# A change to a kernel

A Trainium2 kernel in raw Bass. Each change is traced through the code before it is run; then its result is given, and at the end why.

## The inputs

From the reference program:

~~~python
D_MODEL = 1024
BATCH = 1
SEQ = 256
DEPTH = 1
MIX_WIDTH = D_MODEL
S5_WIDTH = D_MODEL // 4
S5_GROUP_DIM = 16
S5_GROUPS = S5_WIDTH // S5_GROUP_DIM
S5_STATE = 64
SSD_INNER = MIX_WIDTH - S5_WIDTH
SSD_HEAD_DIM = 64
SSD_HEADS = SSD_INNER // SSD_HEAD_DIM
SSD_GROUPS = 4
SSD_HPG = SSD_HEADS // SSD_GROUPS
SSD_STATE = 128
SSD_CONV = 4
SSD_CHUNK = 128
SSD_CONV_DIM = SSD_INNER + 2 * SSD_GROUPS * SSD_STATE
IN_COLS = S5_WIDTH + SSD_INNER + SSD_CONV_DIM + SSD_HEADS
MEM_LEN = 256
XA_HEADS = 4
XA_HEAD_DIM = D_MODEL // XA_HEADS
D_FF = 256 * ((8 * D_MODEL // 3 + 255) // 256)
FFN_CONV = 3
NORM_EPS = 1e-6
DEPTH_2 = 2
N_MIXERS = 3
ROPE_THETA = 500000.0
BLOCK = 128
NEG_INF = -1e30
SWA_HEADS = 16
SWA_KV_HEADS = 4
SWA_HEAD_DIM = D_MODEL // SWA_HEADS
SWA_GROUP = SWA_HEADS // SWA_KV_HEADS
SWA_WINDOW = 128
SWA_ROT = SWA_HEAD_DIM // 4
RWKV_HEAD_DIM = 64
RWKV_HEADS = D_MODEL // RWKV_HEAD_DIM
RWKV_DECAY_LORA = 64
RWKV_A_LORA = 64
RWKV_GATE_LORA = 160
def setup_inputs(seed=0):
    out = dict(first_inputs(seed))
    for name, value in second_inputs(seed + 1).items():
        if name != "x":
            out[name + "_2"] = value
    return out
def setup_inputs(seed=0):
    import zlib
    import numpy as np
    out = dict(_drawn_inputs(seed))
    spreads = {}
    factors = {'s5_lambda_re': 200.0,
     's5_lambda_im': 3.067,
     's5_log_dt': 3.193,
     's5_b_re': 4.183,
     's5_b_im': 4.206,
     's5_c_re': 4.318,
     's5_c_im': 4.279,
     'ssd_conv_b': 3.603,
     'ssd_d': 4.634,
     'ssd_norm_w': 2.705,
     'xa_norm_w': 8.0,
     'mem_norm_w': 8.0,
     'ffn_norm_w': 3.228,
     'ffn_conv_b': 8.0,
     'swa_q_gain_2': 7.111,
     'swa_k_gain_2': 7.47,
     'swa_sinks_2': 8.0,
     'rwkv_w1_2': 4.171,
     'rwkv_w2_2': 4.148,
     'rwkv_lnx_b_2': 24.393,
     'ffn_conv_b_2': 3.328,
     'rwkv_lnx_w_2': 3.202}
    for name, (base, spread) in spreads.items():
        noise = np.random.default_rng([zlib.crc32(name.encode()), seed]).standard_normal(out[name].shape)
        drawn = base * np.exp(spread * noise) if base else spread * noise
        out[name] = __import__('jax').numpy.asarray(drawn.astype(out[name].dtype))
    for name, factor in factors.items():
        out[name] = (out[name] * factor).astype(out[name].dtype)
    return out
~~~

## The kernel

This version passes the check below. Parts that the changes do not touch are left out, as marked.

~~~python
import math
from contextlib import ExitStack
import concourse.bass as bass
import numpy as np
from concourse import mybir
D = 1024
T = 256
P = 128
TT = T // P
KB = D // P
S5_W, S5_TILES = 256, 8
INNER, HEADS, GROUPS = 768, 12, 4
HPG = HEADS // GROUPS
# ... lines 14 to 17 left out
SWA_H, SWA_KV, HD = 16, 4, 64
HALF_ROT = 8
# ... lines 20 to 24 left out
CHUNKS = [("w_in", 6), ("xa_k", 2), ("xa_v", 2), ("w_out", 2), ("xa_q", 2), ("xa_o", 2),
          ("up0", 11), ("down0", 6), ("qkv", 3), ("swa_o", 2), ("up1", 11), ("down1", 6),
          ("rw_r", 2), ("rw_k", 2), ("rw_v", 2), ("lora1", 1), ("lora2", 1), ("rw_o", 2),
          ("up2", 11), ("down2", 6)]
FIRST_CHUNK, _n = {}, 0
for _name, _count in CHUNKS:
    FIRST_CHUNK[_name] = _n
# ... lines 32 to 35 left out
STEPS = [(0, 0), (1, 0), (0, 1), (1, 1)]
HALVES = (0, 1)
SIDE = (slice(0, HD), slice(HD, P))
KEYS_AT = {(0, 4): (0, 0), (0, 5): (0, 1), (2, 0): (1, 0), (2, 1): (1, 1)}
def then_norm(name, first, norm):
    return [(name + "_a", first), (f"tx_{norm}_a", 2), (name + "_b", 4 - first), (f"tx_{norm}_b", 2)]
def tile_group(name, tt, c):
    first = 2 if name[:4] == "down" or name == "qkv" else 3
    if name == "rw_o":
        return (G["rw_o_c"], G["rw_o_b"])[c] if tt == 0 else G["rw_o_a"] + c
    at = (3 if name == "qkv" else 2) * tt + c
    return G[name + "_a"] + at if at < first else G[name + "_b"] + at - first
def norm_group(norm, tt):
    return G[f"tx_{norm}_" + "ab"[1 - tt if norm == "ffn2" else tt]]
def key_products(j, src, half_pair):
    half = half_pair // 2
    return [(f"ab{j}{src}{half}{pp}", 1, "pair") for pp in range(2)]
def levels_of(j, lv):
    out = []
    for h in HALVES:
# ... lines 56 to 61 stand in the diff
def core_pieces(j, lv):
    out = []
    if lv < 4:
        out += [key_products(j, 1, lv // 2 * 2)[lv % 2]]
    if j and (lv < 5 or STEPS[j - 1][1] == 0):
        out += tail_groups(j - 1, TAIL_AT[lv])
    if (j, lv) in KEYS_AT:
        out += [("bk%d%d" % KEYS_AT[j, lv], 1, "pair")]
    if lv >= 4 and j + 1 < len(STEPS):
        out += key_products(j + 1, 0, 2 * (lv - 4))
    if (j, lv) in GATE_AT:
        out += [("gate%d" % GATE_AT[j, lv], 1, "pair")]
    return out
def _groups():
# ... lines 76 to 84 left out
    for u in range(8):
        out += [(f"sw_s{u + 2}", 1, f"pair{u % 2}")] * (u < 6) + [(f"sw_t{u}", 1, "pair2")]
# ... lines 87 to 92 left out
    for j in range(len(STEPS)):
        for lv in range(LEVELS):
            out += levels_of(j, lv)
            out += core_pieces(j, lv)
        out += [(f"tf{j}{h}", 1, "pair") for h in HALVES]
    for piece in ("xs", "u1", "x2", "u2", "ys"):
        out += tail_groups(3, piece)
# ... lines 100 to 106 stand in the diff
    for name, count, *kind in _groups():
        first[name] = len(bank_of)
        for i in range(count):
            if not kind:
                banks, single = [single], (single + 1) % BANKS
            elif kind[0] == "pair":
                banks, pair = [2 * pair, 2 * pair + 1], (pair + 1) % 3
            elif kind[0] in FIXED_PAIRS:
                banks = FIXED_PAIRS[kind[0]]
# ... lines 116 to 123 left out
    return first, bank_of, earlier, read_at
G, BANK_OF, EARLIER, READ_AT = place_groups()
def chunk_last_group():
    last = {}
    def put(name, ends):
        for i, e in enumerate(ends):
            last[FIRST_CHUNK[name] + i] = e
# ... lines 131 to 134 left out
    for name, n in (("w_out", 2), ("xa_o", 2), ("swa_o", 2), ("rw_o", 2), ("qkv", 3)):
        put(name, [tile_group(name, 0 if name == "rw_o" else 1, c) for c in range(n)])
    for i in range(3):
        put(f"up{i}", [G[f"up{i}"] + 2 * c + 1 for c in range(11)])
        put(f"down{i}", [None] * 5 + [tile_group(f"down{i}", 1, 1)])
    put("lora1", [G["lora1"] + 1])
# ... lines 141 to 147 stand in the diff
        ("fcw0", 3 * FB), ("fcb0", FB), ("fcw1", 6 * FB), ("fcb1", 2 * FB),
        ("fcw2", 6 * FB), ("fcb2", 2 * FB),
        ("mu", 48), ("w0", 16), ("a0", 16), ("k_k", 8), ("k_a", 8), ("r_k", 8), ("q_col", 1), ("k_col", 1)]
# ... lines 151 to 182 left out
    for fb in range(KB):
# ... lines 184 to 229 left out
def lay_out(i):
# ... lines 231 to 234 left out
    heads = pair_order()
# ... lines 236 to 304 left out
NORMS = ["mix", "mem", "xa", "ffn0", "final", "swa", "ffn1", "rw", "ffn2"]
# ... lines 306 to 309 left out
def build(nc, io):
    ctx = ExitStack()
    with ctx:
        def sb(name, n, dt=F32):
            return ctx.enter_context(nc.sbuf_tensor(name, [P, n], dt))
        def sem(name):
            return ctx.enter_context(nc.semaphore(name))
# ... lines 317 to 333 left out
        bank = [bank_pair[i // 2][:, 512 * (i % 2):512 * (i % 2) + 512] for i in range(BANKS)]
# ... lines 335 to 350 left out
        def row(name, n, k=0):
            return rows[:, ROW[name] + k:ROW[name] + k + n]
        ident = c_("ident", P)
        psum_full = sem("psum_full")
        bank_read = [sem(f"bank{i}_read") for i in range(BANKS)]
        chunk_in = [sem(f"chunk_in{i}") for i in range(RING)]
        def bank_sem(n):
            return bank_read[BANK_OF[n]]
        def when_read(n):
            return bank_read[READ_AT[n][0]], READ_AT[n][1]
# ... lines 361 to 378 left out
        act_ready = sem("act_ready")
        qk_sums = sem("qk_sums")
        sw_max = sem("sw_max")
# ... lines 382 to 387 stand in the diff
        s5_trig = sem("s5_trig")
        xc_tanh = sem("xc_tanh")
        xc_tap = sem("xc_tap")
# ... lines 391 to 448 left out
        def b_(n, width=512):
            return bank[BANK_OF[n]][:, 0:width]
        def pair_(n):
            return bank_pair[BANK_OF[n] // 2].rearrange("p (b n) -> p b n", b=2)
        def quads_(n):
# ... lines 454 to 459 stand in the diff
            0, 2048, 2048, CONVB * T, 1536, 768, 768, 4 * 384, 1024, 768, 1024)
        uT, E, s5t, y5T, s5b, s5c, cw, yT = carve(15104, 512, 4096, 4608, 512, 512, 512, 512, 1536)
        y5g = thA
# ... lines 463 to 500 left out
        r_AR5 = [arena[:, 4096 + 4096 * d:8192 + 4096 * d].rearrange("p (k i a t) -> p k i a t", k=KB, i=TT, a=2)
# ... lines 502 to 504 left out
        r_vt = r_v.rearrange("p (t d) -> p t d", t=TT)
        r_yt = r_y.rearrange("p (t d) -> p t d", t=TT)
# ... lines 507 to 514 left out
        S = [[slot[14][:, 1024:1536], slot[14][:, 1536:2048]], [r_low, S_last[:, :]]]
        quads = lambda ap: ap.rearrange("p (b k c) -> p b k c", b=2, k=4)
        lent = ring.rearrange("p s (i n) -> p s i n", i=2)
        LA = [[lent[:, 0, 0], lent[:, 0, 1]], [slot[12], slot[13]]]
        LB = [[lent[:, 1, 0], lent[:, 1, 1]], [hflat, xflat]]
        heads = lambda ap: ap.rearrange("p (k a t) -> p k a t", k=8, a=2)
# ... lines 521 to 527 stand in the diff
        gn_sq = slot[2]
        r_oT = three(slot[3])
        ss = tiny(4 * len(NORMS))
        rstd = tiny(2 * len(NORMS))
# ... lines 532 to 550 left out
        def w(name, i=0):
            return ring[:, (FIRST_CHUNK[name] + i) % RING, :]
        block = ctx.enter_context(nc.Block())
        @block.sync
        def _(sync):
            sync.wait_ge(in_x, 16)
            for n in range(N_CHUNKS):
                if n == FIRST_CHUNK["rw_o"]:
                    sync.wait_ge(psum_full, G["ab2011"] + 1)
                    sync.dma_start(gate_w, io["wall"][FIRST_CHUNK["lora2"], :, 2 * D:4 * D]).then_inc(in_gate, 16)
# ... lines 561 to 563 left out
                if n >= RING:
                    before = n - RING
                    if n in LENT:
                        sync.wait_ge(psum_full, LENT[n] + 1)
                    elif CHUNK_LAST[before] is not None:
# ... lines 569 to 575 left out
        def _(act):
# ... lines 577 to 583 left out
            for loaded, dst, src in ((in_x, x, io["x_tok"].rearrange("p (t d) -> p t d", t=TT)),
# ... lines 585 to 588 left out
                act.dma_start(dst, src).then_inc(loaded, 16)
            def square(k, tt, c, src, junk):
                n = 4 * k + 2 * tt + c
                at = slice(512 * c, 512 * c + 512)
                A(junk[:, at], src[:, tt, at], ACT.Square, scale=1 / 32, accum_out=ss[:, n:n + 1]).then_inc(sumsq, 1)
# ... lines 594 to 633 left out
            A(uT, b_(G["u"]), ACT.Copy).then_inc(bank_sem(G["u"]), 1)
# ... lines 635 to 648 left out
            for i in range(4):
                n = G["xa_k"] + i
                act.wait_ge(psum_full, n + 1)
                A(kT[:, 2 * i:2 * i + 2, :], b3(n, 2, T), ACT.Copy).then_inc(bank_sem(n), 1)
            for i in range(4):
# ... lines 654 to 656 left out
                A(v_xa[:, tt, c * 512:c * 512 + 512], b_(n), ACT.Copy).then_inc(bank_sem(n), 1)
            for i in range(2):
                act.wait_ge(psum_full, G["cb"] + i + 1)
                A(cb[:, i * 512:i * 512 + 512], b_(G["cb"] + i), ACT.Copy).then_inc(bank_sem(G["cb"] + i), 1)
            for q in range(3):
# ... lines 662 to 664 left out
                A(out, b_(n).rearrange("p (f t c) -> p f t c", f=2, t=TT), ACT.Copy).then_inc(bank_sem(n), 1)
            act.wait_ge(psum_full, G["b_tok"] + 1)
            A(btok, b_(G["b_tok"]), ACT.Copy).then_inc(bank_sem(G["b_tok"]), 1)
# ... lines 668 to 670 left out
            for q in range(2):
                n = G["state"] + q
                act.wait_ge(psum_full, n + 1)
                A(prevT[:, 384 * q:384 * q + 384], b_(n, 384), ACT.Copy).then_inc(bank_sem(n), 1)
# ... lines 675 to 689 left out
            for i in range(4):
                n = G["xa_q"] + i
                act.wait_ge(psum_full, n + 1)
                A(qT[:, 2 * i:2 * i + 2, :], b3(n, 2, T), ACT.Copy).then_inc(bank_sem(n), 1)
# ... lines 694 to 701 left out
            for h in range(XA_H):
                n = G[f"xa_t{h}"]
                act.wait_ge(psum_full, n + 1)
                A(pT_xa[:, (h % 2) * 512:(h % 2) * 512 + 512], b_(n), ACT.Copy).then_inc(bank_sem(n), 1)
                n = G[f"xa_ov{h}"]
                act.wait_ge(psum_full, n + 1)
                A(oT[:, 2 * h:2 * h + 2, :], b3(n, 2, T), ACT.Copy).then_inc(bank_sem(n), 1)
# ... lines 709 to 766 left out
            def window_columns(u):
                n = G[f"sw_t{u}"]
                act.wait_ge(psum_full, n + 1)
                A(w_pT[:, (u % 4) * 1024:][:, :1024].rearrange("p (b n) -> p b n", b=2), pair_(n), ACT.Copy).then_inc(bank_sem(n), 1)
            def window_out(q):
                n = G[f"sw_ov{q}"]
                act.wait_ge(psum_full, n + 1)
                A(w_oT[:, 2 * q:2 * q + 2, :], b3(n, 2, T), ACT.Copy).then_inc(bank_sem(n), 1)
# ... lines 775 to 790 left out
            for i in range(4):
                n = G["rw_r"] + i
                act.wait_ge(psum_full, n + 1)
                A(r_rT3[:, 2 * i:2 * i + 2, :], b3(n, 2, T), ACT.Copy).then_inc(bank_sem(n), 1)
            for i in range(4):
                n = G["rw_k"] + i
                act.wait_ge(psum_full, n + 1)
                A(r_kT3[:, 2 * i:2 * i + 2, :], b3(n, 2, T), ACT.Copy).then_inc(rw_k_copied, 1)
                act.wait_ge(*when_read(n))
                A(three(kk_sq)[:, 2 * i:2 * i + 2, :], r_kk3[:, 2 * i:2 * i + 2, :], ACT.Square).then_inc(kk_square, 1)
            for i in range(4):
# ... lines 802 to 804 left out
                A(r_vt[:, tt, c * 512:c * 512 + 512], b_(n), ACT.Copy).then_inc(bank_sem(n), 1)
# ... lines 806 to 808 left out
            A(r_low[:, T:2 * T], b_(n)[:, T:2 * T], ACT.Copy).then_inc(bank_sem(n), 1)
# ... lines 810 to 843 left out
            def evict_pair(dst, n):
                act.wait_ge(psum_full, n + 1)
                A(dst, quads_(n), ACT.Copy).then_inc(bank_sem(n), 1)
            def level(j, lv):
                for h in HALVES:
                    evict_pair(Yb[h], G[f"yl{j}{lv}{h}"])
                    if lv:
# ... lines 851 to 865 stand in the diff
                    act.wait_ge(psum_full, n + 1)
                    A(r_oT[:, 4 * q:4 * q + 4, tt * P:(tt + 1) * P], b3(n, 4, P), ACT.Copy).then_inc(bank_sem(n), 1)
            for j in range(len(STEPS)):
                for lv in range(LEVELS):
# ... lines 870 to 872 left out
                    if (j, lv) in KEYS_AT:
# ... lines 874 to 877 left out
                        A(out, pair_(n).rearrange("p a (k c) -> p a k c", k=4), ACT.Copy).then_inc(bank_sem(n), 1)
                    if (j, lv) in GATE_AT:
# ... lines 880 to 882 left out
                        A(gate_t[:, tt * D:(tt + 1) * D].rearrange("p (b n) -> p b n", b=2), pair_(n), ACT.Copy).then_inc(bank_sem(n), 1)
                for h in HALVES:
                    evict_pair(Tf[h], G[f"tf{j}{h}"])
            for tt in (1, 0):
                act.wait_ge(y_centred, 2 - tt)
                A(gn_sq[:, tt * D:(tt + 1) * D], r_yt[:, tt, :], ACT.Square).then_inc(gn_square, 1)
                if tt == 1:
                    for piece in ("xs", "u1", "x2", "u2"):
                        tail(3, piece)
                y_columns(tt)
            for tt in (1, 0):
                squares_of_x(8, tt, "rw_o")
            ffn(2, True)
            for tt in range(TT):
                for c in range(2):
                    act.wait_ge(*when_read(tile_group("down2", tt, c)))
                    at = slice(512 * c, 512 * c + 512)
# ... lines 900 to 902 left out
        def _(pe):
# ... lines 904 to 936 left out
            def features_after_norm(k, norm, name, xT):
                wc = chunk(name)
                order = (1, 0) if norm == "ffn2" else (0, 1)
# ... lines 940 to 1081 left out
            for tt in range(TT):
                for c in range(2):
# ... lines 1084 to 1086 left out
                    for kb in range(KB):
                        src = y5T3[:, kb] if kb < 2 else yT[:, kb - 2]
# ... lines 1089 to 1298 left out
            def tile_of(j):
                d, order = STEPS[j]
                return order if d == 0 else 1 - order
            def products(j, src, half, pp):
                n = G[f"ab{j}{src}{half}{pp}"]
                free(n)
                d, tile = STEPS[j][0], tile_of(j)
                for i in range(2):
                    for s in range(2):
                        fb = 4 * half + 2 * pp + i
                        ins = mm(pair_(n)[:, s, i * 256:(i + 1) * 256],
                                 lhsT=(r_bh3, r_kh3)[src][d][SIDE[s], fb, tile * P:(tile + 1) * P],
                                 rhs=r_AR5[d][SIDE[s], fb, tile, :, :].rearrange("p a t -> p (a t)"), start=True, stop=True)
                ins.then_inc(psum_full, 1)
            def four_tiles(n, stationary, moving):
                q = quads_(n)
                for k in range(4):
                    for swap in (0, 1):
                        for r in (0, 1):
                            ins = mm(q[SIDE[r ^ swap], r, k], lhsT=stationary(r, swap, k), rhs=moving(r, swap, k),
                                     start=True, stop=True, tile_position=(HD * r, HD * (r ^ swap)))
                ins.then_inc(psum_full, 1)
            def unit(r, swap, k):
                return ident[SIDE[r], SIDE[r]]
            def blocks(ap):
                return lambda r, swap, k: ap[SIDE[r], r ^ swap, k]
            def level(j, lv):
                for h in HALVES:
# ... lines 1327 to 1330 left out
                    else:
                        for pp in range(2):
                            pe.wait_ge(*when_read(G[f"ab{j}0{h}{pp}"]))
                    L = heads(LA[STEPS[j][0]][h])
                    four_tiles(n, lambda r, swap, k: L[SIDE[r], 4 * swap + k, 0, SIDE[r ^ swap]], blocks(Tc[h]) if lv else unit)
# ... lines 1336 to 1339 left out
                for h in HALVES:
                    n = G[f"tl{j}{lv}{h}"]
                    free(n)
                    pe.wait_ge(*when_read(G[f"yl{j}{lv}{h}"]))
# ... lines 1344 to 1372 stand in the diff
                    for swap in (0, 1):
                        r, hl = e ^ swap, 4 * swap + 2 * (k % 2) + k // 2
                        ins = mm(pair_(n)[SIDE[e], swap, (hl % 4) * HD:(hl % 4 + 1) * HD], lhsT=Tf[h][SIDE[r], e, k],
# ... lines 1376 to 1409 stand in the diff
                free(n)
                for i in range(2):
                    pe.wait_ge(*when_read(G[f"bk{j}{i}"]))
                for f4 in range(4):
                    for s in range(2):
                        fb, hl = 4 * h + f4, 2 * f4 + s
                        out = b_(n)[SIDE[s], f4 * HD:(f4 + 1) * HD]
                        mm(out, lhsT=r_bk[:, (2 * fb + s) * HD:][:, :HD], rhs=Ub[h][:, hl * HD:(hl + 1) * HD],
                           start=True, stop=False, tile_position=(0, HD * s))
                        ins = mm(out, lhsT=r_bk[:, D + (2 * fb + s) * HD:][:, :HD],
                                 rhs=r_vt[:, tile, (2 * fb + s) * HD:][:, :HD], start=False, stop=True,
                                 tile_position=(0, HD * s))
                ins.then_inc(psum_full, 1)
            def tokens_of_keys(j, i):
                n, d, tile = G[f"bk{j}{i}"], STEPS[j][0], tile_of(j)
                free(n)
                for a in range(2):
                    for q in range(4):
                        ins = nc.tensor.transpose(pair_(n)[:, a, q * P:(q + 1) * P],
                                                  (r_bh3, r_kh3)[a][d][:, 4 * i + q, tile * P:(tile + 1) * P], ident)
                ins.then_inc(psum_full, 1)
            def gate(tt):
# ... lines 1432 to 1435 left out
                for c in range(2):
                    mm(pair_(n)[:, c, :], lhsT=r_sg[:, tt * P:(tt + 1) * P], rhs=gate_w[:, c * 512:][:, :512],
                       start=True, stop=False)
                    ins = mm(pair_(n)[:, c, :], lhsT=r_sg[0:32, T + tt * P:][:, :P], rhs=gate_w[0:32, D + c * 512:][:, :512],
                             start=False, stop=True)
                ins.then_inc(psum_full, 1)
            for h in HALVES:
                for pp in range(2):
                    products(0, 0, h, pp)
            for j in range(len(STEPS)):
                for lv in range(LEVELS):
# ... lines 1447 to 1461 stand in the diff
                        tokens_of_keys(*KEYS_AT[j, lv])
                    if lv >= 4 and j + 1 < len(STEPS):
                        for pp in range(2):
                            products(j + 1, 0, lv - 4, pp)
                    if (j, lv) in GATE_AT:
                        gate(GATE_AT[j, lv])
                for h in HALVES:
                    n = G[f"tf{j}{h}"]
# ... lines 1470 to 1485 stand in the diff
                    transposes(G[f"tx_y{tt}"] + q, [r_yt[:, tt, (4 * q + f) * P:][:, :P] for f in range(4)])
                for q in range(2):
                    pe.wait_ge(*when_read(G[f"tx_y{tt}"] + q))
                for c in range(2):
                    if tt == 0 and c == 1:
                        norm_transposes(8, 1, norm_group("ffn2", 1), xn)
                    tokens(tile_group("rw_o", tt, c), chunk("rw_o", c), 0, 512, r_oT, tt)
            ffn(2, 8, None)
        @block.vector
        def _(dve):
# ... lines 1496 to 1501 left out
            V = nc.vector
            tt_ = V.tensor_tensor
            ts_ = V.tensor_scalar
            stt = V.scalar_tensor_tensor
# ... lines 1506 to 1508 left out
            def normalise(k, tt, src, out):
                dve.wait_ge(rstd_ready, RSTD_AT[k, tt])
                ts_(out[:, tt, :], src[:, tt, :], rstd[:, 2 * k + tt:2 * k + tt + 1], None, ALU.mult).then_inc(normed, 1)
# ... lines 1512 to 1516 left out
            def residual(name, tt):
                for c in range(2):
                    n = tile_group(name, tt, c)
                    dve.wait_ge(psum_full, n + 1)
                    part = x[:, tt, c * 512:(c + 1) * 512]
                    tt_(part, part, b_(n), ALU.add).then_inc(bank_sem(n), 1)
# ... lines 1523 to 1538 left out
            V.memset(hT_flat[:, :], 0.0).then_inc(constants_made, 1)
# ... lines 1540 to 1599 left out
            def xc_silu(i):
                dve.wait_ge(xc_tanh, i + 1)
                part = xc[:, 2 * i:2 * i + 2, :]
# ... lines 1603 to 1658 left out
            V.tensor_copy(acs, b_(n, 48)).then_inc(bank_sem(n), 1)
# ... lines 1660 to 1688 left out
            for tt in range(TT):
# ... lines 1690 to 1704 left out
                def lmul(g):
                    dve.wait_ge(lc_exp, GROUPS * tt + g + 1)
                    part = Lc[:, g * 384:(g + 1) * 384].rearrange("p (h l) -> p h l", h=HPG)
                    dve.wait_ge(*when_read(G["cb"] + tt))
                    tt_(part, part, tiled(cb[:, tt * 512 + g * P:][:, :P], HPG), ALU.mult).then_inc(lc_ready, 1)
# ... lines 1710 to 1718 left out
                for q in range(2):
                    n = G[f"diag{tt}"] + q
                    dve.wait_ge(psum_full, n + 1)
                    part = y_t[:, tt, 384 * q:384 * (q + 1)]
                    tt_(part, part, b_(n, 384), ALU.add).then_inc(bank_sem(n), 1)
# ... lines 1724 to 1727 left out
            for q in range(2):
# ... lines 1729 to 1732 left out
                part = y_t[:, 1, 384 * q:384 * (q + 1)]
# ... lines 1734 to 1751 left out
            for h in range(XA_H):
# ... lines 1753 to 1755 left out
                for tt in range(TT):
                    part = p_xa[:, h * 512 + tt * T:][:, :T]
# ... lines 1758 to 1760 left out
            def ffn(i):
                nb_ = FB if i == 0 else 2 * FB
                shifts = [(1, 1), (2, 0)] if i == 0 else [(1, 0), (-1, 2)]
                def taps(n, acc, first_fb):
                    for m, (s, tap) in enumerate(shifts):
                        for j in range(2):
                            fb = first_fb + j
                            out = acc[:, j * T + s:(j + 1) * T] if s > 0 else acc[:, j * T:(j + 1) * T + s]
                            src = b_(n)[:, j * T:(j + 1) * T - s] if s > 0 else b_(n)[:, j * T - s:(j + 1) * T]
# ... lines 1770 to 1775 left out
                def finish(c):
# ... lines 1777 to 1782 left out
                    if i == 0:
# ... lines 1784 to 1787 left out
                        V.tensor_copy(mx[:, 0:1], mhalf).then_inc(act_ready, 1)
# ... lines 1789 to 1813 left out
            for tt in range(TT):
                for c in range(3):
                    count = 8 if c < 2 else 4
                    dve.wait_ge(*when_read(tile_group("qkv", tt, c)))
                    V.tensor_reduce(qss[:, 20 * tt + 8 * c:][:, :count], h64b(w_sq[:, c * 512:][:, :HD * count]), AX, ALU.add).then_inc(qk_sums, 1)
                dve.wait_ge(qk_sums, 3 * tt + 3)
                part = qss[:, 20 * tt:20 * tt + 20]
# ... lines 1821 to 1827 left out
                x1, x2 = qk[:, :, 0:HALF_ROT], qk[:, :, HALF_ROT:rot]
# ... lines 1829 to 1835 left out
                tt_(x2, t[2], t[3], ALU.add).then_inc(roped, 1)
# ... lines 1837 to 1852 left out
            def window_p(u):
# ... lines 1854 to 1857 left out
                for m in range(4):
                    part = w_p[:, (u % 4) * 1024 + m * T:][:, :T]
# ... lines 1860 to 1905 left out
            for q in range(4):
                n = G["kk_bc"] + q
                dve.wait_ge(psum_full, n + 1)
                part = r_kk3[:, 2 * q:2 * q + 2, :]
                tt_(part, part, b3(n, 2, T), ALU.mult).then_inc(bank_sem(n), 1)
# ... lines 1911 to 1913 left out
            def rw_prepare(d):
# ... lines 1915 to 1917 left out
                for fb in range(KB):
                    keep, src, out = c_(f"keep{d}", T), hf3[:, fb, :], xn3[:, fb, :]
                    if d:
                        keep, src, out = keep[:, ::-1], src[:, ::-1], out[:, ::-1]
# ... lines 1922 to 1953 left out
                for h in HALVES:
                    plain, swap = slice(8 * h, 8 * h + 4), slice(8 * h + 4, 8 * h + 8)
                    step(tt_(both[:, plain, 0, :], tiled_(r_kk)[:, plain], tiled_(hflat)[:, plain], ALU.mult))
                    ins = tt_(sides(both[:, swap, 0, :]), sides(tiled_(r_kk)[:, swap])[:, :, ::-1],
                              sides(tiled_(hflat)[:, swap])[:, :, ::-1], ALU.mult)
# ... lines 1959 to 1961 left out
                if d == 0:
                    V.tensor_copy(r_bon, b_(n, 32)).then_inc(bank_sem(n), 1)
# ... lines 1964 to 1967 left out
            for r in (0, 1):
                step(V.tensor_copy(id64[SIDE[r], :], ident[SIDE[r], SIDE[r]]))
# ... lines 1970 to 1972 left out
            def products(j, src, half, pp):
                d = STEPS[j][0]
                n = G[f"ab{j}{src}{half}{pp}"]
                dve.wait_ge(psum_full, n + 1)
                dst = (LA, LB)[src][d][half][:, 1024 * pp:1024 * pp + 1024].rearrange("p (s i c) -> p s i c", s=2, i=2)
                mask = masks[:, MSK_DIR * d + 256 * pp:][:, :256].unsqueeze(1).unsqueeze(1).to_broadcast([P, 2, 2, 256])
                V.copy_predicated(dst, mask, pair_(n).rearrange("p s (i c) -> p s i c", i=2)).then_inc(bank_sem(n), 1)
            def level(j, lv):
                m0 = MSK_DIR * STEPS[j][0] + 512 + HD * lv
                mask = masks[:, m0:m0 + HD].unsqueeze(1).unsqueeze(1).to_broadcast([P, 2, 4, HD])
                for h in HALVES:
                    n = G[f"tl{j}{lv}{h}"]
                    dve.wait_ge(psum_full, n + 1)
# ... lines 1986 to 2000 stand in the diff
                dve.wait_ge(e_state, d + 1)
                S4 = S[d][h].rearrange("p (k s c) -> p k s c", k=4, s=2)
                for s in range(2):
                    ins = tt_(S4[SIDE[s], :, s, :], b3(n, 4, HD)[SIDE[s]],
                              spread(r_fac[SIDE[s], 8 * d + 4 * h:8 * d + 4 * h + 4], HD), ALU.mult)
                ins.then_inc(bank_sem(n), 1)
            def bonus_terms(tt):
                at = slice(tt * D, (tt + 1) * D)
                gate_, bonus_ = gate_t[:, at], bonus_t[:, at]
                h16 = lambda ap: ap.rearrange("p (h c) -> p h c", c=HD)
                for h in HALVES:
                    dve.wait_ge(*when_read(G[f"ss1{h}"]))
                dve.wait_ge(*when_read(G["bonus1"]))
                do(tt_(h16(bonus_), h16(r_vt[:, tt, :]), spread(r_bon[:, 16 * tt:16 * tt + 16], HD), ALU.mult))
                dve.wait_ge(in_lnx, 32)
                do(tt_(bonus_, bonus_, lnx[:, D:2 * D], ALU.add))
                dve.wait_ge(*when_read(G[f"gate{tt}"]))
                step(tt_(bonus_, bonus_, gate_, ALU.mult))
                step(tt_(gate_, gate_, lnx[:, 0:D], ALU.mult))
# ... lines 2020 to 2027 stand in the diff
                sum_, mean, var = gn_s[:, part], gn_m[:, part], gn_q[:, part]
                do(V.tensor_reduce(sum_, y16, AX, ALU.add))
                do(ts_(mean, sum_, 1 / HD, None, ALU.mult))
# ... lines 2031 to 2034 left out
                do(V.tensor_reduce(var, gn_sq[:, at].rearrange("p (h c) -> p h c", c=HD), AX, ALU.add))
# ... lines 2036 to 2039 left out
                do(tt_(r_yt[:, tt, :], r_yt[:, tt, :], gate_t[:, at], ALU.mult))
                tt_(r_yt[:, tt, :], r_yt[:, tt, :], bonus_t[:, at], ALU.add).then_inc(y_normalised, 1)
            dve.wait_ge(abkr_ready, 2)
            for d in range(2):
                for h in HALVES:
                    step(V.memset(S[d][h], 0.0))
            settle()
            dve.wait_ge(lent_zero, 2)
            for h in HALVES:
                for pp in range(2):
                    products(0, 0, h, pp)
            for j in range(len(STEPS)):
                for lv in range(LEVELS):
                    level(j, lv)
                    if lv < 4:
# ... lines 2055 to 2063 stand in the diff
                        if lv == 4 and j == 0:
                            dve.wait_ge(kept_zero, 2)
                        for pp in range(2):
# ... lines 2067 to 2074 stand in the diff
            for tt in range(TT):
                residual("down2", tt)
        @block.gpsimd
        def _(pool):
# ... lines 2079 to 2088 left out
            def inverse_root(out, src, n, count, eps, name):
                do(g.tensor_scalar(src, src, 1 / count, eps, ALU.mult, ALU.add))
                g.tensor_tensor(out, src, mhalf[0:src.shape[0]].to_broadcast([src.shape[0], n]), ALU.pow).then_inc(name, 1)
            def rms(k, tt):
                pool.wait_ge(sumsq, SUMSQ_AT[k, tt])
                n = 4 * k + 2 * tt
                do(g.tensor_scalar(ss[:, n:n + 1], ss[:, n:n + 1], EPS, ss[:, n + 1:n + 2], ALU.add, ALU.add))
                g.tensor_tensor(rstd[:, 2 * k + tt:][:, :1], ss[:, n:n + 1], mhalf, ALU.pow).then_inc(rstd_ready, 1)
# ... lines 2097 to 2132 left out
            for j in range(S5_TILES):
                pool.wait_ge(s5_scanned, j + 1)
                src = sgs[j % 2]
# ... lines 2136 to 2185 left out
~~~

## The check

Each version is built for the chip and then run in the instruction-level simulator with its race detector on. The run must end, and the outputs must be finite and agree with the reference within bounds. A version can fail by a data race, a semaphore race, a deadlock, NaN or inf, wrong values, a read of memory that it has not written, or a refusal by the build. The simulator fills memory that was never written with NaN and refuses most reads of bytes that still belong to an earlier tile. The race detector takes semaphore waits and drains, with what follows from them, as order. Queue order serves between TensorE's matmuls and transposes, except in the row-tile case below; on another engine it does not order a compute instruction's write after an earlier compute instruction's read, whatever the distance. It also counts as data races, when nothing orders them, two engines on one PSUM bank and 32-partition quadrant, reads included; two matmuls from different row tiles of one tiling mode into one bank and quadrant; and two Pool instructions in which different Q7 cores both read or both write the same 16 partitions, the cores being counted from each operand's start partition. A wait on an engine's compute instruction covers its earlier compute instructions. Most reads of SBUF or PSUM bytes last written under another tensor's name are refused, padding included.

## Change 1, to the kernel above

~~~diff
--- before.py
+++ after.py
@@ -56,6 +56,8 @@
         out += [(f"yl{j}{lv}{h}", 1, "pair")] + [(f"tt{j}{lv}{h}", 1, "pair")] * (lv > 0)
     return out + [(f"tl{j}{lv}{h}", 1, "pair") for h in HALVES]
 def tail_groups(j, piece):
+    if piece in ("xs", "x2", "ys"):
+        return [(f"{piece}{j}", 1, "pair3")]
     return [(f"{piece}{j}{h}", 1, "pair" if piece[0] == "u" else 6 + h) for h in HALVES]
 GATE_AT = {(3, 4): 1, (3, 5): 0}
 TAIL_AT = {0: "xs", 1: "u1", 2: "x2", 3: "u2", 4: "ys", 5: "ss"}
@@ -100,7 +102,7 @@
     out += [("tx_y1", 2), ("rw_o_a", 2), ("tx_y0", 2), ("rw_o_c", 1), ("tx_ffn2_a", 2), ("rw_o_b", 1), ("tx_ffn2_b", 2)]
     out += [("up2", 22), ("down2_a", 2), ("down2_b", 2)]
     return out
-FIXED_PAIRS = {f"pair{i}": [2 * i, 2 * i + 1] for i in range(3)}
+FIXED_PAIRS = {f"pair{i}": [2 * i, 2 * i + 1] for i in range(4)}
 def place_groups():
     first, bank_of, earlier, read_at = {}, [], [], []
     users, reads, single, pair = {}, [0] * BANKS, 0, 0
@@ -141,7 +143,7 @@
     put("lora2", [G["al1"] + 3])
     return last
 CHUNK_LAST = chunk_last_group()
-LENT = {FIRST_CHUNK["rw_o"]: G["ys21"], FIRST_CHUNK["rw_o"] + 1: G["ys21"], FIRST_CHUNK["up2"]: G["u231"]}
+LENT = {FIRST_CHUNK["rw_o"]: G["ys2"], FIRST_CHUNK["rw_o"] + 1: G["ys2"], FIRST_CHUNK["up2"]: G["u231"]}
 COLS = [("mix_norm", 8), ("lam_re", 8), ("lam_im", 8), ("log_dt", 8), ("s5_d", 2),
         ("conv_w", 4 * CONVB), ("conv_b", CONVB), ("ssd_norm", XB), ("xa_norm", 8), ("mem_norm", 8),
         ("ffn_norm0", 8), ("ffn_norm1", 8), ("ffn_norm2", 8), ("tok_norm0", 8), ("tok_norm1", 8),
@@ -382,6 +384,8 @@
         masks_made = sem("masks_made")
         cum_done = sem("cum_done")
         y_centred = sem("y_centred")
+        xs_diagonal = sem("xs_diagonal")
+        ys_first_pass = sem("ys_first_pass")
         y_normalised = sem("y_normalised")
         s5_dt = sem("s5_dt")
         s5_mag = sem("s5_mag")
@@ -454,6 +458,8 @@
             return pair_(n)[:, :, 0:256].rearrange("p b (k c) -> p b k c", k=4)
         def halves_(n):
             return bank_pair[BANK_OF[n] // 2].rearrange("p (m k) -> p m k", m=4)
+        def both_halves(n):
+            return pair_(n).rearrange("p b (h n) -> p b h n", h=2)
         def b3(n, a, w):
             return bank[BANK_OF[n]][:, 0:a * w].rearrange("p (a w) -> p a w", a=a)
         kT, v_xa, xc, xdt, xdtd, prevT, Lc, cb, triD, thA = carve(
@@ -521,7 +527,9 @@
         half_of = lambda ap, h: ap[:, 512 * h:512 * h + 512]
         Tc, Tt, Yb = [[quads(half_of(ap, h)) for h in HALVES]
                       for ap in (lent[:, 2, 0, 0:1024], lent[:, 2, 0, 1024:2048], lent[:, 2, 1, 0:1024])]
-        Xb = [half_of(lent[:, 2, 1, 1024:2048], h) for h in HALVES]
+        Xb_both = lent[:, 2, 1, 1024:2048]
+        Xb = [half_of(Xb_both, h) for h in HALVES]
+        by_parity = lambda ap: ap.rearrange("p (h b n) -> p b h n", h=2, b=2)
         Tf = [quads(half_of(slot[11][:, 0:1024], h)) for h in HALVES]
         Ub = [half_of(slot[11][:, 1024:2048], h) for h in HALVES]
         gate_w, gate_t, lnx, bonus_t = slot[6], slot[7], slot[8], slot[10]
@@ -851,15 +859,17 @@
                         evict_pair(Tt[h], G[f"tt{j}{lv}{h}"])
             def tail(j, piece):
                 d = STEPS[j][0]
+                if piece[0] == "x":
+                    n = G[f"{piece}{j}"]
+                    act.wait_ge(psum_full, n + 1)
+                    A(by_parity(Xb_both), both_halves(n), ACT.Copy).then_inc(bank_sem(n), 1)
+                    return
                 for h in HALVES:
                     n = G[f"{piece}{j}{h}"]
                     act.wait_ge(psum_full, n + 1)
-                    if piece[0] == "x":
-                        A(Xb[h], b_(n), ACT.Copy).then_inc(bank_sem(n), 1)
-                    else:
-                        low = (piece == "u1") == (d == 0)
-                        at = slice(0, HD) if low else slice(HD, P)
-                        A(Ub[h][at].rearrange("p (b n) -> p b n", b=2), pair_(n)[at, :, 0:256], ACT.Copy).then_inc(bank_sem(n), 1)
+                    low = (piece == "u1") == (d == 0)
+                    at = slice(0, HD) if low else slice(HD, P)
+                    A(Ub[h][at].rearrange("p (b n) -> p b n", b=2), pair_(n)[at, :, 0:256], ACT.Copy).then_inc(bank_sem(n), 1)
             def y_columns(tt):
                 for q in range(2):
                     n = G[f"tx_y{tt}"] + q
@@ -1344,29 +1354,61 @@
                     if lv:
                         pe.wait_ge(*when_read(G[f"tt{j}{lv}{h}"]))
                     four_tiles(n, blocks(Tt[h]) if lv else unit, blocks(Yb[h]))
-            def x_start(j, h):
+            def adder(n):
+                pair, begun = pair_(n), set()
+                def add(h, hl, r, c, lhsT, rhs):
+                    bank_, at = hl // 4, 256 * h + HD * (hl % 4)
+                    start = (bank_, c) not in begun
+                    begun.add((bank_, c))
+                    return mm(pair[SIDE[c], bank_, at:at + HD], lhsT=lhsT, rhs=rhs, start=start, stop=True,
+                              skip_group_check=not start, tile_position=(HD * r, HD * c))
+                return add
+            def state_part(add, j, a, swap):
+                d, tile = STEPS[j][0], tile_of(j)
+                for h in HALVES:
+                    for f in range(2):
+                        for c in (0, 1):
+                            for s in (0, 1):
+                                f4 = f + 2 * (s ^ c ^ swap)
+                                ins = add(h, 2 * f4 + s, s, c, r_AR5[d][SIDE[s], 4 * h + f4, tile, a, SIDE[c]],
+                                          S[d][h][SIDE[s], (2 * f4 + s) * HD:(2 * f4 + s + 1) * HD])
+            def head_of(k):
+                return 4 * (k // 4) + 2 * (k % 2) + k // 2 % 2
+            def x_start(j):
                 d, order = STEPS[j]
-                n, tile, B = G[f"xs{j}{h}"], tile_of(j), heads(LB[d][h])
+                n, tile = G[f"xs{j}"], tile_of(j)
                 free(n)
-                for pp in range(2):
-                    pe.wait_ge(*when_read(G[f"ab{j}1{h}{pp}"]))
+                for h in HALVES:
+                    for pp in range(2):
+                        pe.wait_ge(*when_read(G[f"ab{j}1{h}{pp}"]))
+                    if order:
+                        pe.wait_ge(*when_read(G[f"ss{j - 2}{h}"]))
+                add = adder(n)
+                def part(h, k, r, c):
+                    hl = head_of(k)
+                    return add(h, hl, r, c, heads(LB[d][h])[SIDE[r], k, 0, SIDE[c]],
+                               r_vt[SIDE[r], tile, (8 * h + hl) * HD:][:, :HD])
                 if order:
-                    pe.wait_ge(*when_read(G[f"ss{j - 2}{h}"]))
-                for f4 in range(4):
-                    fb, pp = 4 * h + f4, f4 // 2
-                    if order:
-                        mm(b_(n)[:, f4 * P:(f4 + 1) * P], lhsT=r_AR5[d][:, fb, tile, 0, :],
-                           rhs=S[d][h][:, f4 * P:(f4 + 1) * P], start=f4 == 0, stop=False)
-                    for s in range(2):
-                        k, hl = 4 * pp + 2 * s + f4 % 2, 2 * f4 + s
-                        ins = mm(b_(n)[:, hl * HD:(hl + 1) * HD], lhsT=B[:, k, 0, :],
-                                 rhs=r_vt[:, tile, (2 * fb + s) * HD:][:, :HD], start=order == 0 and hl == 0, stop=hl == 7)
+                    state_part(add, j, 0, 0)
+                for h in HALVES:
+                    for k in range(4):
+                        for swap in (0, 1):
+                            for r in (0, 1):
+                                ins = part(h, k + 4 * swap, r, r ^ swap)
+                ins.then_inc(xs_diagonal, 1)
+                pe.wait_ge(xs_diagonal, j + 1)
+                if order:
+                    state_part(add, j, 0, 1)
+                for h in HALVES:
+                    for k in range(4):
+                        for swap in (0, 1):
+                            ins = part(h, k + 4 * swap, d, (1 - d) ^ swap)
                 ins.then_inc(psum_full, 1)
             def block_solve(j, h, piece):
                 first = STEPS[j][0]
                 n, e = G[f"{piece}{j}{h}"], first if piece == "u1" else 1 - first
                 free(n)
-                pe.wait_ge(*when_read(G[f"{'xs' if piece == 'u1' else 'x2'}{j}{h}"]))
+                pe.wait_ge(*when_read(G[f"{'xs' if piece == 'u1' else 'x2'}{j}"]))
                 if piece == "u1":
                     pe.wait_ge(*when_read(G[f"tf{j}{h}"]))
                 for k in range(4):
@@ -1376,34 +1418,44 @@
                                  rhs=Xb[h][SIDE[r], hl * HD:(hl + 1) * HD], start=True, stop=True,
                                  tile_position=(HD * r, HD * e))
                 ins.then_inc(psum_full, 1)
-            def x_finish(j, h):
+            def x_finish(j):
                 first = STEPS[j][0]
-                n, L = G[f"x2{j}{h}"], heads(LA[first][h])
-                pe.wait_ge(*when_read(G[f"xs{j}{h}"]))
-                pe.wait_ge(*when_read(G[f"u1{j}{h}"]))
-                for k in range(4):
-                    for swap in (0, 1):
-                        hl, r = 4 * swap + 2 * (k % 2) + k // 2, (1 - first) ^ swap
-                        ins = mm(b_(n)[SIDE[r], hl * HD:(hl + 1) * HD], lhsT=L[SIDE[first], 4 * swap + k, 0, SIDE[r]],
-                                 rhs=Ub[h][SIDE[first], hl * HD:(hl + 1) * HD], start=False, stop=True,
-                                 skip_group_check=True, tile_position=(HD * first, HD * r))
-                ins.then_inc(psum_full, 1)
-            def y_out(j, h):
+                n = G[f"x2{j}"]
+                pe.wait_ge(*when_read(G[f"xs{j}"]))
+                for h in HALVES:
+                    L = heads(LA[first][h])
+                    pe.wait_ge(*when_read(G[f"u1{j}{h}"]))
+                    for k in range(4):
+                        for swap in (0, 1):
+                            hl, c = head_of(k + 4 * swap), (1 - first) ^ swap
+                            at = 256 * h + HD * (hl % 4)
+                            ins = mm(pair_(n)[SIDE[c], swap, at:at + HD], lhsT=L[SIDE[first], 4 * swap + k, 0, SIDE[c]],
+                                     rhs=Ub[h][SIDE[first], hl * HD:(hl + 1) * HD], start=False, stop=True,
+                                     skip_group_check=True, tile_position=(HD * first, HD * c))
+                ins.then_inc(psum_full, 1)
+            def y_out(j):
                 d, order = STEPS[j]
-                n, tile, A, B = G[f"ys{j}{h}"], tile_of(j), heads(LA[d][h]), heads(LB[d][h])
+                n, tile = G[f"ys{j}"], tile_of(j)
                 free(n)
-                pe.wait_ge(*when_read(G[f"u2{j}{h}"]))
-                for f4 in range(4):
-                    fb = 4 * h + f4
+                for h in HALVES:
+                    pe.wait_ge(*when_read(G[f"u2{j}{h}"]))
+                add = adder(n)
+                def part(src, h, k, r, c):
+                    hl = head_of(k)
+                    rhs = r_vt[SIDE[r], tile, (8 * h + hl) * HD:][:, :HD] if src else Ub[h][SIDE[r], hl * HD:(hl + 1) * HD]
+                    return add(h, hl, r, c, heads((LA, LB)[src][d][h])[SIDE[r], k, 1, SIDE[c]], rhs)
+                for swap in (0, 1):
                     if order:
-                        mm(b_(n)[:, f4 * P:(f4 + 1) * P], lhsT=r_AR5[d][:, fb, tile, 1, :],
-                           rhs=S[d][h][:, f4 * P:(f4 + 1) * P], start=True, stop=False)
-                    for s in range(2):
-                        k, hl = 4 * (f4 // 2) + 2 * s + f4 % 2, 2 * f4 + s
-                        out = b_(n)[:, hl * HD:(hl + 1) * HD]
-                        mm(out, lhsT=A[:, k, 1, :], rhs=Ub[h][:, hl * HD:(hl + 1) * HD], start=order == 0, stop=False)
-                        ins = mm(out, lhsT=B[:, k, 1, :], rhs=r_vt[:, tile, (2 * fb + s) * HD:][:, :HD],
-                                 start=False, stop=order == 0 or s == 1)
+                        state_part(add, j, 1, swap)
+                    for src in (1, 0):
+                        for h in HALVES:
+                            for k in range(4):
+                                part(src, h, k + 4 * swap, 0, 0)
+                                part(src, h, k + 4 * swap, 1, 1)
+                                ins = part(src, h, k + 4 * (1 - swap), d, 1 - d)
+                    if swap == 0:
+                        ins.then_inc(ys_first_pass, 1)
+                        pe.wait_ge(ys_first_pass, j + 1)
                 ins.then_inc(psum_full, 1)
             def s_out(j, h):
                 n, tile = G[f"ss{j}{h}"], tile_of(j)
@@ -1447,15 +1499,15 @@
                     level(j, lv)
                     if lv < 4:
                         products(j, 1, lv // 2, lv % 2)
+                    if j and lv == 0:
+                        x_start(j - 1)
+                    if j and lv == 2:
+                        x_finish(j - 1)
+                    if j and lv == 4:
+                        y_out(j - 1)
                     for h in HALVES:
-                        if j and lv == 0:
-                            x_start(j - 1, h)
                         if j and lv in (1, 3):
                             block_solve(j - 1, h, TAIL_AT[lv])
-                        if j and lv == 2:
-                            x_finish(j - 1, h)
-                        if j and lv == 4:
-                            y_out(j - 1, h)
                         if j and lv == 5 and STEPS[j - 1][1] == 0:
                             s_out(j - 1, h)
                     if (j, lv) in KEYS_AT:
@@ -1470,16 +1522,13 @@
                     free(n)
                     pe.wait_ge(*when_read(G[f"tl{j}{LEVELS - 1}{h}"]))
                     four_tiles(n, blocks(Tc[h]), unit)
-            for h in HALVES:
-                x_start(3, h)
+            x_start(3)
             for h in HALVES:
                 block_solve(3, h, "u1")
-            for h in HALVES:
-                x_finish(3, h)
+            x_finish(3)
             for h in HALVES:
                 block_solve(3, h, "u2")
-            for h in HALVES:
-                y_out(3, h)
+            y_out(3)
             for tt in (1, 0):
                 pe.wait_ge(y_normalised, 2 - tt)
                 for q in range(2):
@@ -1986,15 +2035,15 @@
                     if lv == 0:
                         dve.wait_ge(t_identity, 2 * j + h + 1)
                     V.copy_predicated(Tc[h], mask, quads_(n)).then_inc(bank_sem(n), 1)
-            def y_sum(j, h):
+            def y_sum(j):
                 d, order = STEPS[j]
-                n, tile = G[f"ys{j}{h}"], order if d == 0 else 1 - order
+                n, tile = G[f"ys{j}"], order if d == 0 else 1 - order
                 dve.wait_ge(psum_full, n + 1)
-                part = r_yt[:, tile, h * 512:(h + 1) * 512]
+                part = by_parity(r_yt[:, tile, :])
                 if j < 2:
-                    V.tensor_copy(part, b_(n)).then_inc(bank_sem(n), 1)
+                    V.tensor_copy(part, both_halves(n)).then_inc(bank_sem(n), 1)
                 else:
-                    tt_(part, part, b_(n), ALU.add).then_inc(bank_sem(n), 1)
+                    tt_(part, part, both_halves(n), ALU.add).then_inc(bank_sem(n), 1)
             def s_scale(j, h):
                 n, d = G[f"ss{j}{h}"], STEPS[j][0]
                 dve.wait_ge(psum_full, n + 1)
@@ -2020,8 +2069,7 @@
             def group_norm(tt):
                 for j in range(len(STEPS)):
                     if (STEPS[j][1] if STEPS[j][0] == 0 else 1 - STEPS[j][1]) == tt:
-                        for h in HALVES:
-                            dve.wait_ge(*when_read(G[f"ys{j}{h}"]))
+                        dve.wait_ge(*when_read(G[f"ys{j}"]))
                 y16 = r_yt[:, tt, :].rearrange("p (h c) -> p h c", c=HD)
                 part = slice(16 * tt, 16 * tt + 16)
                 at = slice(tt * D, (tt + 1) * D)
@@ -2055,9 +2103,9 @@
                         if lv == 0 and j < 2:
                             dve.wait_ge((lent_zero, kept_zero)[j], 4)
                         products(j, 1, lv // 2, lv % 2)
+                    if j and lv == 4:
+                        y_sum(j - 1)
                     for h in HALVES:
-                        if j and lv == 4:
-                            y_sum(j - 1, h)
                         if j and lv == 5 and STEPS[j - 1][1] == 0:
                             s_scale(j - 1, h)
                     if lv >= 4 and j + 1 < len(STEPS):
@@ -2067,8 +2115,7 @@
                             products(j + 1, 0, lv - 4, pp)
             group_norm(1)
             bonus_terms(0)
-            for h in HALVES:
-                y_sum(3, h)
+            y_sum(3)
             group_norm(0)
             residual_and_norm("rw_o", 8, "ffn2", "ffn_norm2")
             ffn(2)
~~~

### Trace

1. The diff in its order.
- `tail_groups`: xs, x2 and ys become one group per step j on "pair3". u stays on "pair" and ss stays on bank 6+h.
- `FIXED_PAIRS` gains pair3 = [6, 7].
- `LENT` uses `G["ys2"]` in place of `G["ys21"]`.
- Two semaphores are added, `xs_diagonal` and `ys_first_pass`.
- Two views are added, `both_halves` on PSUM and `by_parity` on SBUF. `Xb_both` names the 1024 columns behind both `Xb[h]`.
- ACT `tail`: one copy now serves xs or x2.
- PE: `adder`, `state_part` and `head_of` are added, `x_start` and `y_out` are rewritten as 64x64 tiles, and `x_finish`, in 64x64 tiles already, becomes joint. `block_solve` waits on the joint group.
- PE loops call the three once per step. DVE `y_sum` is joint, and `group_norm` waits once per j.

2. Does the PE still count `psum_full` in group order? At (j, lv) the list holds key_products, the tail group, bk, next products, gate. The PE runs `products(j, 1, ...)`, then `x_start` (lv 0), `x_finish` (2) or `y_out` (4), then the h loop (u1/u2 at 1 and 3, ss at 5), then `tokens_of_keys`, products, gate. Each joint group has one `ins.then_inc(psum_full, 1)`. The end runs xs3, u13\*, x23, u23\*, ys3, as the list does. The order agrees.

3. Banks. `BANK_OF` for a pair group must be 6, so that `pair_(n)` is `bank_pair[3]`; the lines filling it are left out, but other fixed pairs take the same branch. xs, x2 and ys then increment `bank_read[6]`. ss0 increments bank 6 and ss1 bank 7. The bank-6 sequence for j = 0 is xs (ACT), x2 (ACT), ys (DVE), ss00 (DVE). Can two of these increments pass each other? x2 starts after `pe.wait_ge(*when_read(G[f"xs{j}"]))`, ys after `free(n)`, ss after `free(n)`, and xs1 after its own `free(n)`. Each increment follows a PE group that waited for the one before, so no semaphore race appears. The body of `free` is left out.

4. Head indices. Products place fb = 4\*half+2\*pp+i and side s at k = 4pp+2s+i, so the head is hl = 2(2pp+i)+s = 4pp+2i+s. `head_of(k)` gives 4(k//4)+2(k%2)+(k//2%2), the same. For k = 6: 4+0+1 = 5, and pp=1, s=1, i=0 gives 5. Bank hl//4 = k//4 and column 256h+64(hl%4) put both h in one bank without overlap.

5. `x_start` first pass: which row tile writes which bank and half? Parts go to bank `swap`, row r, column r^swap. Bank 0 gets (0,0) and (1,1). Bank 1 gets (0,1) and (1,0). `state_part(…, 0)` has f4 = f+2(s^c), so its bank is f4//2 = s^c, with row s and column c. That is bank 0 diagonal and bank 1 crossed, the same assignment. Each bank and 64-partition half meets one row tile. The Trainium skill (PSUM page) says that two row tiles of one tiling mode on one bank and quadrant collide; here they use different quadrants.

6. Second pass. Its state part has bank s^c^1: bank 0 gets (0,1) and (1,0), bank 1 gets (0,0) and (1,1). The parts use row d, column (1-d)^swap: d=0 gives bank 0 (0,1) and bank 1 (0,0); d=1 gives bank 0 (1,0) and bank 1 (1,1). These match the state part within the pass but change row tile against the first pass. `ins.then_inc(xs_diagonal, 1)` on the last first-pass matmul and `pe.wait_ge(xs_diagonal, j + 1)` separate them. The wait covers earlier PE instructions, and j runs 0..3 in order, so values 1..4 are met once each.

7. Are omitted blocks really zero? The a=0 queries of swapped feature blocks were written with reversed sides: `sides(both[:, swap, 0, :])`, for fb%4 ≥ 2, that is k ≥ 4. For those, column half c is token half c^1. The diagonal is therefore c = r^1, which the first pass does, and keys d to queries 1-d is c = (1-d)^1 = d, which the second does. The omitted block is keys 1-d to queries d, against the direction of step d; the mask constants are left out, but `x_finish` also uses only key half `first`. The state operand `S[d][h][SIDE[s], (2 * f4 + s) * HD...]` is the only block that `s_scale` writes, the rest staying memset zero. Its f4 range over s, c and both passes covers every (f4, s, c) once.

8. Written bits. `start = (bank_, c) not in begun` sets one start per bank and half. The Trainium skill says first_mm clears the bank over the quadrants written, and later matmuls overwrite clear columns and add to set ones. For order 1, bank 0, c=0: state starts with heads 0 and 2; parts from row 0 add to 0 and 2 and overwrite 1 and 3; the second pass adds state heads 1 and 3. No second start clears them. For order 0 every head and half is covered in the first pass. No column is left unwritten.

9. `x_finish`, first=0: bank 0 row 0 to half 1, bank 1 row 0 to half 0; first=1 mirrors it. No start is set, so it adds to xs columns whose bits remain set; no group uses banks 6 or 7 between. The xs read and u1 reads are waited for, so ACT is off the banks and Ub is written.

10. `y_out`, swap 0: bank 0 gets (0,0),(1,1), bank 1 gets (d,1-d); state part 0 gives bank 0 diagonal and bank 1 crossed, including (d,1-d). Swap 1: bank 1 diagonal, bank 0 (d,1-d), matching state part 1. `ys_first_pass` separates the passes as in step 6. For order 0, bank 1 half d begins in the second pass with its own start, which touches only half d's quadrants. Both src are covered. The reversed a=0 write does not touch a=1, and the old code read a=1 in natural order too. Sums agree with the old products.

11. Operand legality: each lhsT is 64x64 on SIDE[r], each rhs 64x64 on the same SIDE, and tile_position is (64r, 64c) with output on SIDE[c]. These are multiples of 32 matching starts, as the TensorE page requires.

12. ACT copy: source (b, h, n) at 512b+256h+n; target at 512h+256b+n. `Xb[h]` reads hl\*64 = 256(hl//4)+64(hl%4), which agrees. Could the joint copy overwrite Xb still being read? The x2 copy waits `psum_full` past u1 of both halves; the next xs copy waits past u2 of both. Those waits cover the PE reads.

13. DVE `y_sum`: one PSUM operand, the same permutation, 1024 columns of `r_yt[:, tile, :]`. The in-place add at j=2 reads tile 1 written at j=1. The ys1 read increment gates a later PE group on pair3, whose completion gates ys2, so it is ordered; j=3 after j=0 likewise. `group_norm` waits for ys reads. `group_norm(1)` precedes `y_sum(3)`; ACT issues tt=1's Square before `tail(3, ...)`, so no cycle forms.

14. `LENT`: rw_o chunks wait for ys2, the last use of the direction-0 LA and LB (STEPS[2] = (0,1)). Its increment sits on the last matmul, after both halves. `G["u231"]` still exists, since u keeps per-half names. Other uses of removed names in left-out lines cannot be seen.

15. Forecast: no fault was found. The riskiest access is the second-pass accumulation from the other row tile into banks 6 and 7, closed by `pe.wait_ge(xs_diagonal, j + 1)` and `pe.wait_ge(ys_first_pass, j + 1)`. What remains is the unseen pair bookkeeping for pair3 mixed with the single ss banks. The version is expected to pass.

Verdict before the run: it passes the check (chance of passing: 87 in 100).

### Result

The version passed the check.

## Why change 1 passed

A near version failed with a data race:

~~~text
PsumBankConflict: PSUM bank conflict (core 0): PE WRITE(banks3) and the earlier PE WRITE(banks3) both use PSUM bank 6, partitions 64-95, and nothing orders them: the earlier instruction is PE instruction #2888 and engine PE is only synchronized with PE instructions through #2822. PSUM collision: two Tensor Engine matmuls from different row tiles (stationary operands at SBUF partitions 64 and 0, tiling mode 64x64) write the same PSUM bank quadrant (partitions 64-127 and 64-127) without ordering. The PE array runs different row tiles of one tiling mode concurrently; on trn2 this is NRT error 1004 (PSUM_COLLISION) at 4 or more fp32 columns per matmul and silently wrong sums at 1-2 columns.
[cut]
~~~

From that version to this one:

~~~diff
--- before.py
+++ after.py
@@ -385,4 +385,6 @@
         cum_done = sem("cum_done")
         y_centred = sem("y_centred")
+        xs_diagonal = sem("xs_diagonal")
+        ys_first_pass = sem("ys_first_pass")
         y_normalised = sem("y_normalised")
         s5_dt = sem("s5_dt")
@@ -1362,14 +1364,13 @@
                               skip_group_check=not start, tile_position=(HD * r, HD * c))
                 return add
-            def state_part(add, j, a):
+            def state_part(add, j, a, swap):
                 d, tile = STEPS[j][0], tile_of(j)
                 for h in HALVES:
                     for f in range(2):
-                        for swap in (0, 1):
-                            for c in (0, 1):
-                                for s in (0, 1):
-                                    f4 = f + 2 * (s ^ c ^ swap)
-                                    add(h, 2 * f4 + s, s, c, r_AR5[d][SIDE[s], 4 * h + f4, tile, a, SIDE[c]],
-                                        S[d][h][SIDE[s], (2 * f4 + s) * HD:(2 * f4 + s + 1) * HD])
+                        for c in (0, 1):
+                            for s in (0, 1):
+                                f4 = f + 2 * (s ^ c ^ swap)
+                                ins = add(h, 2 * f4 + s, s, c, r_AR5[d][SIDE[s], 4 * h + f4, tile, a, SIDE[c]],
+                                          S[d][h][SIDE[s], (2 * f4 + s) * HD:(2 * f4 + s + 1) * HD])
             def head_of(k):
                 return 4 * (k // 4) + 2 * (k % 2) + k // 2 % 2
@@ -1384,15 +1385,19 @@
                         pe.wait_ge(*when_read(G[f"ss{j - 2}{h}"]))
                 add = adder(n)
-                if order:
-                    state_part(add, j, 0)
                 def part(h, k, r, c):
                     hl = head_of(k)
                     return add(h, hl, r, c, heads(LB[d][h])[SIDE[r], k, 0, SIDE[c]],
                                r_vt[SIDE[r], tile, (8 * h + hl) * HD:][:, :HD])
+                if order:
+                    state_part(add, j, 0, 0)
                 for h in HALVES:
                     for k in range(4):
                         for swap in (0, 1):
                             for r in (0, 1):
-                                part(h, k + 4 * swap, r, r ^ swap)
+                                ins = part(h, k + 4 * swap, r, r ^ swap)
+                ins.then_inc(xs_diagonal, 1)
+                pe.wait_ge(xs_diagonal, j + 1)
+                if order:
+                    state_part(add, j, 0, 1)
                 for h in HALVES:
                     for k in range(4):
@@ -1436,18 +1441,20 @@
                     pe.wait_ge(*when_read(G[f"u2{j}{h}"]))
                 add = adder(n)
-                if order:
-                    state_part(add, j, 1)
                 def part(src, h, k, r, c):
                     hl = head_of(k)
                     rhs = r_vt[SIDE[r], tile, (8 * h + hl) * HD:][:, :HD] if src else Ub[h][SIDE[r], hl * HD:(hl + 1) * HD]
                     return add(h, hl, r, c, heads((LA, LB)[src][d][h])[SIDE[r], k, 1, SIDE[c]], rhs)
-                alternate = [(h, k + 4 * pp) for h in HALVES for k in range(4) for pp in range(2)]
-                for src in (1, 0):
-                    for i, (h, k) in enumerate(alternate + [(None, None)]):
-                        if k is not None:
-                            for r in (0, 1):
-                                part(src, h, k, r, r)
-                        if i:
-                            ins = part(src, *alternate[i - 1], d, 1 - d)
+                for swap in (0, 1):
+                    if order:
+                        state_part(add, j, 1, swap)
+                    for src in (1, 0):
+                        for h in HALVES:
+                            for k in range(4):
+                                part(src, h, k + 4 * swap, 0, 0)
+                                part(src, h, k + 4 * swap, 1, 1)
+                                ins = part(src, h, k + 4 * (1 - swap), d, 1 - d)
+                    if swap == 0:
+                        ins.then_inc(ys_first_pass, 1)
+                        pe.wait_ge(ys_first_pass, j + 1)
                 ins.then_inc(psum_full, 1)
             def s_out(j, h):
~~~

The likeliest break was two 64x64 row tiles writing one bank and 64-partition half without order. In `x_start` the first pass gives bank `swap` row r and column `r ^ swap`, so each bank half meets one row tile. The second pass brings the other row tile to some of those halves. `ins.then_inc(xs_diagonal, 1)` and `pe.wait_ge(xs_diagonal, j + 1)` stand between the passes, and `ys_first_pass` does the same in `y_out`. `state_part` takes `swap`, so its tiles fall in the pass that uses the same pairing.

The near version had no such waits. Its `state_part` ran both swaps together, and its `y_out` alternated `part(src, h, k, r, r)` with `part(src, *alternate[i - 1], d, 1 - d)`. Its message names bank 6, stationary operands at partitions 64 and 0, mode 64x64, both writing partitions 64-127, with PE synchronized with itself only through #2822. The message does not name the function; `x_start` fits, since it runs before `y_out` and already holds such a pair. The rule is in the message and in the PSUM page: queue order does not separate different row tiles of one tiling mode on one bank and quadrant.

On a chip. No chip run of this version is shown, and a pass in the simulator leaves that open.

The trace in hindsight. Right, and steps 5, 6 and 10 decided it: pairing by bank and half, then a wait between passes. Step 3 rested on the left-out bank bookkeeping and body of `free`, step 7 on the left-out mask constants. The pass settles, for the simulator, step 15's doubt about pair3 mixed with the single ss banks, and step 14's about removed names in unseen lines. Step 6's count holds: j from 0 to 3, waits 1 to 4.

To carry over. When full-height matmuls are split into row tiles, list row tile against bank and 64-partition half for every matmul, state terms included, and check that a semaphore wait or an explicit drain separates any two row tiles of one tiling mode sharing one.
